# A change to a kernel

A Trainium2 kernel in raw Bass. Each change is traced through the code before it is run; then its result is given, and at the end why.

## The inputs

From the reference program:

~~~python
D_MODEL = 1024
BATCH = 1
SEQ = 1024
DEPTH = 2
DEC_BATCH = 8
DEC_SEQ = 1
PAST_LEN = 4096
PAGE_SIZE = 128
N_AB = (DEPTH + 1) // 2
N_C = DEPTH // 2
SB_HEADS = 8
SB_HEAD_DIM = 64
SB_WIDTH = SB_HEADS * SB_HEAD_DIM
SB_BLOCK = 128
SB_LOGIT_BIAS_INIT = -8.0
GDN_HEADS = 4
GDN_DK = 128
GDN_DV = 128
GDN_WIDTH = GDN_HEADS * GDN_DV
GDN_CONV_DIM = GDN_HEADS * (2 * GDN_DK + GDN_DV)
CONV_W = 4
GDN_CHUNK = 64
AB_SIZES = (SB_WIDTH, SB_WIDTH, SB_WIDTH, SB_WIDTH, GDN_CONV_DIM, GDN_WIDTH, GDN_HEADS, GDN_HEADS)
AB_IN = 4 * SB_WIDTH + GDN_CONV_DIM + GDN_WIDTH + 2 * GDN_HEADS
AB_OUT = SB_WIDTH + GDN_WIDTH
RET_HEADS = 4
RET_DK = D_MODEL // RET_HEADS
RET_DV = 2 * D_MODEL // RET_HEADS
RET_WIDTH = RET_HEADS * RET_DV
RET_CHUNK = 128
ROPE_BASE = 10000.0
C_SIZES = (RET_HEADS * RET_DK, RET_HEADS * RET_DK, RET_WIDTH, RET_WIDTH)
C_IN = 2 * RET_HEADS * RET_DK + 2 * RET_WIDTH
MEM_LEN = 256
XA_HEADS = 4
XA_HEAD_DIM = D_MODEL // XA_HEADS
NORM_EPS = 1e-6
~~~

## The kernel

This version passes the check below. Parts that the changes do not touch are left out, as marked.

~~~python
import concourse.bass as bass
import numpy as np
from concourse import mybir
from contextlib import ExitStack
from dataclasses import dataclass
D = 1024
T = 1024
S = 8
NT = T + S
MEM = 256
PAST_PAGES = 32
PAGE = 128
N_PHYS = 320
SBH, SBD = 8, 64
GH = 4
XH, XD = 4, 256
RH = 4
KT = D // 128
NCH = 3
CH = NT // NCH
CHUNK = 128
NCK = T // CHUNK
# ... lines 23 to 28 left out
AB_TILES = 33
C_Q, C_K, C_V, C_PLAIN, C_Z, C_TILES = 0, 8, 16, 32, 32, 48
# ... lines 31 to 71 left out
def retention_tables():
# ... lines 73 to 82 left out
        out[h, :, 258] = np.exp(lg[h])
# ... lines 84 to 89 stand in the diff
        return s
# ... lines 91 to 94 left out
    def early_inputs(self, sp, src, tile0):
        for kt in range(KT):
            sp.dma_start(self.y[:, kt, :], src[tile0 + kt, :, 0:CH]).then_inc(self.y_in[kt], 16)
    def early_cross(self, xq, kv, kv0, mem_k, s0, layer):
        def then(sp, t, mm_done, done, stored):
            q, kk, vt, cached = cross_views(self)
# ... lines 101 to 114 left out
    def warm(self, pe, n, bank):
        for _ in range(n):
# ... lines 117 to 126 stand in the diff
    if after_first:
        after_first()
    if n > 1:
        with eng.Fori(1, n) as i:
# ... lines 131 to 146 left out
def pair_views(k, hi, lo):
    t1 = (hi[:, 0:4, CH:2 * CH], lo[:, 0:4, CH:2 * CH])
    t2 = (k.x_halves[:, 0:4, 2 * CH:NT], k.x_halves[:, 4:8, 2 * CH:NT])
    t4 = (k.y_halves[:, 0:4, :], k.y_halves[:, 4:8, :])
    return t1, t2, t4
def quarter(k, row, col):
    return k.x[:, 4 * row:4 * row + 4, CH * col:CH * col + CH]
SEG_STD0, SEG_M1, SEG_M4, SEG_M2, SEG_M6, SEG_M5, SEG_M7, SEG_STD1, SEG_M3, SEGS = range(10)
# ... lines 155 to 160 stand in the diff
    with ExitStack() as ctx:
        def sem(name):
            return k.semaphore(k.name(name))
        raw, loaded, seen = k.raw, k.raw_in, list(k.raw_n)
        t3_words = ctx.enter_context(nc.sbuf_tensor(k.name("t3_halves"), [128, 2, 4, CH], f32r))
# ... lines 166 to 193 left out
        st_std0, st_std1, st11, st12, st21, st22 = (sem(f"stored_{n}") for n in ("s0", "s1", "11", "12", "21", "22"))
# ... lines 195 to 208 left out
        def _(sp):
            def store(i, u, cols, src, made, stored):
                sp.wait_ge(made, i + 1)
                sp.dma_start(out[2 * i + u, :, cols], src).then_inc(stored, 16)
            def store_sum(i, u, cols, src, made, gated, stored):
                if silu(i):
                    sp.wait_ge(gated, i + 1 - plain)
                else:
# ... lines 217 to 222 stand in the diff
                    sp.wait_ge(s_done, 4 * (i + 1))
                    for u in range(2):
                        sp.dma_start(raw[:, u, :], w[w0 + 2 * (i + 1) + u]).then_inc(loaded[u], 16)
                else:
                    sp.wait_ge(lo_done, nth[i, HALF_A21])
                    sp.wait_ge(s_done, 4 * (i + 1))
                    k.early_weights(sp, next_weights)
                store(i, 0, c2, o_std0, out_std0, st_std0)
                store(i, 0, c0, o11, out11, st11)
                store_sum(i, 1, c1, o22, out22, act22, st22)
# ... lines 233 to 240 stand in the diff
                for u in range(2):
# ... lines 242 to 253 left out
                if i:
# ... lines 255 to 261 stand in the diff
        @block.vector
# ... lines 263 to 319 left out
        def _(act):
# ... lines 321 to 330 left out
            def evacuate(i, seg, dst, src, stored, done):
                act.wait_ge(mm_done, SEGS * i + seg + 1)
                if i:
                    act.wait_ge(stored, 16 * i)
                act.activation(dst, src, AF.Silu if silu(i) else AF.Copy).then_inc(done, 1)
            def gate(i, o, made, done):
                if silu(i):
                    act.wait_ge(made, i + 1)
                    act.activation(o, o, AF.Silu).then_inc(done, 1)
# ... lines 340 to 345 stand in the diff
            for h in (HALF_S1, HALF_S3, HALF_A21):
                high(0, h)
            for i in range(P):
                evacuate(i, SEG_STD0, o_std0, F0, st_std0, out_std0)
# ... lines 350 to 373 left out
        def _(pe):
# ... lines 375 to 385 left out
            for i in range(P):
# ... lines 387 to 420 left out
                product(F1, a22, std_bottom, False, True).then_inc(mm_done, 1)
# ... lines 422 to 428 stand in the diff
class Pass:
    w: object
    w0: int
    load: tuple = None
    norm: tuple = None
# ... lines 434 to 439 stand in the diff
    PASS = NCH * KT
    N = PASS * len(passes)
    LOADS = [p for p in passes if p.load]
    R = len(LOADS)
    RES = PASS * R
# ... lines 445 to 449 left out
    with ExitStack() as ctx:
        def sb(name, shape, dt=f32):
            return ctx.enter_context(nc.sbuf_tensor(k.name(name), shape, dt))
        def sem(name):
            return k.semaphore(k.name(name))
        raw, loaded, w_seen = k.raw, k.raw_in, list(k.raw_n)
        y, y_in, y_seen = k.y, k.y_in, list(k.y_n)
        w_hi, w_lo = (k.w_halves[:, KT * KT * 128 * j:KT * KT * 128 * (j + 1)].rearrange("p (t n) -> p t n", t=KT)
                      for j in range(2))
        sq = sb("sq", [128, 2, CH])
        scaled_x = sb("scaled", [128, 4, CH])
# ... lines 461 to 467 stand in the diff
             "w_hi_done", "w_lo_done", "mm_done", "x_hi_done", "x_lo_done", "resid_done", "sq_done", "add_done", "sum_done",
             "log_done", "r_done", "scaled_done", "n_hi_done", "n_lo_done", "out_done", "first_high", "first_low"))
        def cols(c):
            return slice(CH * c, CH * c + CH)
# ... lines 472 to 507 left out
        def _(sp):
# ... lines 509 to 513 left out
            def inputs(q, kt):
                if q >= 1:
                    sp.wait_ge(x_lo_done, KT * (q - 1) + kt + 1)
                src, tile0 = LOADS[q // NCH].load
                sp.dma_start(y[:, kt, :], src[tile0 + kt, :, cols(q % NCH)]).then_inc(y_in[kt], 16)
            def store(n):
# ... lines 520 to 522 left out
                sp.dma_start(p.out[n % KT, :, cols(chunk_of(n))], y[:, j % 4, :]).then_inc(stored[j % 4], 16)
            def store_final(c, kt):
                sp.wait_ge(scaled_done, KT * c + kt + 1)
                sp.dma_start(final[2][kt - 1:kt + 1, :, cols(c)].rearrange("t p n -> p t n"),
                             scaled_x[:, (kt - 1) % 4:(kt - 1) % 4 + 2, :]).then_inc(stored[kt // 2 % 2], 16)
# ... lines 528 to 533 stand in the diff
                    inputs(*at)
                for m in weight_at(n):
                    weights(m)
                if restore is not None:
                    for m in restore_at(n):
                        if m >= KT:
                            sp.wait_ge(restored[m % KT], 16 * (m // KT))
# ... lines 541 to 558 left out
            if final:
# ... lines 560 to 567 stand in the diff
                act.wait_ge(loaded[m % RAW], 16 * (w_seen[m % RAW] + m // RAW + 1))
# ... lines 569 to 710 left out
        def _(pe):
# ... lines 712 to 735 left out
            for n in range(2, END):
# ... lines 737 to 744 left out
                if n % KT == 0 and n >= RES:
                    pe.wait_ge(n_lo_done, n + KT - RES)
                if n >= BANKS:
                    pe.wait_ge(*((resid_done, n - BANKS + 1) if n - BANKS < RES else (out_done, n - BANKS - RES + 1)))
                for kt in range(KT):
# ... lines 750 to 756 stand in the diff
            k.y_n[kt] += NCH * R
# ... lines 758 to 764 left out
def sb_prompt(k, ab, og, cache_k, cache_v, keep):
# ... lines 766 to 768 left out
    PAIRS = SBH // 2
    NT_ = NS * PAIRS
    NZ = 5
    ZB, OB, SB = 0, NZ, NZ + 2
# ... lines 773 to 776 left out
    pt, bias_all, qbc, pa, osT, raw, vt = keep.pt, keep.bias_all, keep.qbc, keep.a, keep.osT, keep.kq_raw, keep.vt
# ... lines 778 to 781 left out
        _, c, i = SB_STEPS[t % NS]
        return max(0, 128 * i - 512 * c)
    def top(t):
        _, c, i = SB_STEPS[t % NS]
# ... lines 786 to 789 left out
        return sum(not last_block(x) for x in range(t))
    def bias(t):
        p, u, _, _ = step(t)
        return bias_all[:, 2 * p + u:2 * p + u + 1]
    with ExitStack() as ctx:
        def sb(name, shape, dt=f32):
            return ctx.enter_context(nc.sbuf_tensor(k.name(name), shape, dt))
        def sem(name):
            return k.semaphore(k.name(name))
# ... lines 799 to 810 stand in the diff
        sp_ = sb("softplus", [128, 3, 512])
# ... lines 812 to 817 stand in the diff
        acc_done, sum_done, a_done, av_done, og_done, stored, zeroed = (
            sem(x) for x in ("acc", "sum", "a", "av", "og", "stored", "zeroed"))
        kp_in, vp_in = ([sem(f"{n}{u}") for u in range(2)] for n in ("k_pages_in", "v_pages_in"))
        (prod_done, red_done, zb_done, pzc_done, pe_done, pl_done, psp_done, suf_done, psum_done, t_done, pa_done,
         pv_done, om_done, col_done, os_done, s_gate_in, s_gated_done, s_stored) = (
# ... lines 823 to 826 left out
        def _(sp):
# ... lines 828 to 849 left out
            for p in range(PAIRS):
                for j in range(NJ):
                    if j == 2:
# ... lines 853 to 855 left out
                        if p + 1 < PAIRS:
# ... lines 857 to 859 left out
                            sp.dma_start(vt[:, 0:T], ab[AB_V + 1 + p][:, 0:T]).then_inc(v_in, 16)
# ... lines 861 to 864 left out
            sp.dma_start(s_gate[:, :, :], ab[AB_Z:AB_Z + 4, :, T:NT].rearrange("t p n -> p t n")).then_inc(s_gate_in, 16)
# ... lines 866 to 873 stand in the diff
                if p:
                    pe.wait_ge(v_in, 16 * p)
                for j in range(4):
                    t = 4 * half + j
                    last = pe.transpose(ps[:, bank, 128 * j:128 * j + 128], vt[:, t * 128:t * 128 + 128], k.c("ident"))
# ... lines 879 to 942 left out
            for p in range(PAIRS):
                last_pair, values_too, scores_too = p == PAIRS - 1, p + NW < S, p + NW + 1 < S
                for s in range(NS):
# ... lines 946 to 958 left out
                    if s in VALUES_IN_AT and not last_pair:
# ... lines 960 to 964 left out
# ... lines 965 to 971 stand in the diff
# ... lines 972 to 1170 left out
def head(k, x_t, mem_t, tables, w_ab, w_mem, gains, g_col, hi, lo, ab, mem_kv, keep):
    k.recycle()
    nc, ALU, AF, f32, f32r, ps = k.nc, k.ALU, k.AF, k.f32, k.f32r, k.ps
    N = len(HEAD_ORDER)
# ... lines 1175 to 1178 left out
    with ExitStack() as ctx:
        def sb(name, shape, dt=f32):
            return ctx.enter_context(nc.sbuf_tensor(k.name(name), shape, dt))
        def sem(name):
            return k.semaphore(k.name(name))
# ... lines 1184 to 1188 left out
        sq, sumsq, rstd = sb("sq", [128, 2, NT]), keep.vt, sb("rstd", [128, NT])
# ... lines 1190 to 1196 left out
            sem(n) for n in ("sq", "add", "sum", "log", "rstd", "y", "x_hi", "x_lo"))
# ... lines 1198 to 1347 left out
def sample_buffers(k, ctx):
    nc, f32 = k.nc, k.f32
    def sb(name, shape, dt=f32):
        return ctx.enter_context(nc.sbuf_tensor(k.name(name), shape, dt))
# ... lines 1352 to 1363 left out
def weave(k, w_ab, hi, lo, ab, cache_k, cache_v, page_table, bias, keep):
# ... lines 1365 to 1371 left out
    N = NE + TILES_A
    SUMB, CB, OB = 6, 6, 7
    pt, bias_all, qbc, a, osT = keep.pt, keep.bias_all, keep.qbc, keep.a, keep.osT
    with ExitStack() as ctx:
        def sb(name, shape, dt=f32):
            return ctx.enter_context(nc.sbuf_tensor(k.name(name), shape, dt))
        def sem(name):
            return k.semaphore(k.name(name))
# ... lines 1380 to 1390 left out
        stored = [sem(f"w_stored{n}") for n in range(2)]
# ... lines 1392 to 1589 left out
        def _(pe):
# ... lines 1591 to 1658 left out
                    values(s, j)
# ... lines 1660 to 1665 stand in the diff
    with ExitStack() as ctx:
        def sb(name, shape):
            return ctx.enter_context(nc.sbuf_tensor(k.name(name), shape, f32))
        def sem(name):
            return k.semaphore(k.name(name))
# ... lines 1671 to 1684 left out
        stored = sem("st")
        NG, NTT = NCK * GH, NCK + 1
# ... lines 1687 to 1713 left out
        def _(sp):
# ... lines 1715 to 1729 left out
            sp.dma_start(conv[NQK:N].rearrange("t p n -> p t n"), y[:, NQK:N, :]).then_inc(v_stored, 16)
# ... lines 1731 to 1736 stand in the diff
        @block.gpsimd
# ... lines 1738 to 1747 left out
        def _(pe):
            def chunk_rows(n):
                if n >= 3:
                    pe.wait_ge(row_copied, n - 2)
                for j in range(4):
                    a = 4 * n + j
                    last = pe.matmul(ps[:, 4 + n % 3, 128 * j:128 * j + 128],
# ... lines 1755 to 1761 stand in the diff
                last = pe.transpose(turned[0:n, 8 * t:8 * t + 8], raw[:, 128 * t:128 * t + n], k.c("ident")[0:8, 0:8])
            last.then_inc(transposed, 1)
            k.warm(pe, 4, 2)
# ... lines 1765 to 1926 left out
def gdn(k, ab, conv, conv_ends, og, gains, a_log, dt_bias, state_in, state_p, state_s, copies, next_weights):
    nc, ALU, AF, f32, ps = k.nc, k.ALU, k.AF, k.f32, k.ps
    NG = NCK * GH
# ... lines 1930 to 1941 stand in the diff
    assert NCK == 2 * GH
    NP = 2 * GH
    NI = NCK // 2
    LEVELS = 7
    with ExitStack() as ctx:
        def sb(name, shape):
            return ctx.enter_context(nc.sbuf_tensor(k.name(name), shape, f32))
        def sem(name):
            return k.semaphore(k.name(name))
        q, kk, v = (sb(n, [128, GH, 2 * CHUNK]) for n in ("gq", "gk", "gv"))
# ... lines 1952 to 1956 left out
        loaded, v_in, clip_done, exp_done, dec_done = (sem(n) for n in ("loaded", "v_in", "clip", "exp", "dec"))
        kk_done, qk_done, a0_done, attn_done = sem("kk"), sem("qk"), sem("a0d"), sem("attn")
        bm_done, p1_done, m1_done, p2_done, p3_done, t_done, tt_done = (
            sem(n) for n in ("bm", "p1", "m1d", "p2", "p3", "td", "ttd"))
# ... lines 1961 to 1975 stand in the diff
        qkv_in, scaled_done, decayed, rows_done, st_done, so_done, st_stored = (
            sem(n) for n in ("qkv_in", "scaled", "decayed", "rows", "st", "so", "st_st"))
        st_in = [sem(f"st_in{h}") for h in range(GH)]
        out_stored, gate_in = ([sem(f"{n}{u}") for u in range(2)] for n in ("out_st", "gate_in"))
# ... lines 1980 to 2024 left out
        def _(sp):
            def load(dst, j, i, landed):
                sp.dma_start(dst[:, :, :], conv[GH * j:GH * j + GH, :, 2 * CHUNK * i:2 * CHUNK * (i + 1)]
                             .rearrange("h p n -> p h n")).then_inc(landed, 16)
# ... lines 2029 to 2055 left out
            for i in range(NI):
# ... lines 2057 to 2069 left out
                    store_out(a)
# ... lines 2071 to 2076 stand in the diff
            store_states(3)
            sp.wait_ge(s_done, NCK + 1)
            sp.dma_start(state_p, s[:, NCK % 2]).then_inc(p_stored, 16)
# ... lines 2080 to 2089 stand in the diff
                for j in range(NP):
                    g = NP * i + j
                    last = dve.tensor_scalar(dec[:, j, :], gc_rows[:, g, :], cols[:, 0, g:g + 1], 0.0, ALU.subtract, ALU.min)
                last.then_inc(clip_done, 1)
# ... lines 2094 to 2315 left out
        def _(pe):
# ... lines 2317 to 2486 left out
            squares_sum(NCK - 1)
# ... lines 2488 to 2494 stand in the diff
    lows = KT * KT * 128
    q = [view(0, 2 * T, 2), view(4096, 2 * T, 2)]
    kk, vt = ([view(a + 2 * MEM * j, 2 * MEM, 2) for a in (lows, lows + 5120)] for j in range(2))
    cached = [view(a, 2 * D, 2) for a in (2048, lows + 1024, 6144, lows + 3072)]
# ... lines 2499 to 2504 stand in the diff
    PER = T // BT
    NBATCH = XH * PER
# ... lines 2507 to 2514 left out
    with ExitStack() as ctx:
        def sb(name, shape, dt=f32):
            return ctx.enter_context(nc.sbuf_tensor(k.name(name), shape, dt))
        def sem(name):
            return k.semaphore(k.name(name))
        q, kk, vt, cached = cross_views(k)
        v = sb("xa_v", [128, 2, MB, XD])
# ... lines 2522 to 2528 stand in the diff
        qs = sb("xs_q", [128, KT, S])
# ... lines 2530 to 2533 left out
        zt = sb("xs_zt", [NR, MEM])
# ... lines 2535 to 2541 stand in the diff
            sem(n) for n in ("q_in", "rows", "dot", "zt", "smx", "snmx", "se", "srs", "sp", "st", "spt", "pv", "om",
                             "col", "so", "so_st", "zeroed", "qt", "sel", "qr_hi", "qr_lo"))
# ... lines 2544 to 2546 left out
            return cached_in[i % NKV], 16 * (i // NKV + (i % NKV >= 2))
# ... lines 2548 to 2561 stand in the diff
                elif i >= NKV:
                    sp.wait_ge(dot_done, i - NKV + 1)
                src = mem_k[s0 + i] if i < S else mem_v[s0 + i - S]
                sp.dma_start(cached[i % NKV], src.rearrange("(b p) n -> p b n", p=128)).then_inc(cached_in[i % NKV], 16)
            def store(n):
# ... lines 2567 to 2579 stand in the diff
                    if NKV + 2 * n + j < 2 * S:
                        cache(NKV + 2 * n + j)
            store(NBATCH - 2)
            sp.wait_ge(so_done, 1)
            sp.dma_start(og[0:KT, :, T:NT].rearrange("t p n -> p t n"), so[:, :, :]).then_inc(so_stored, 16)
# ... lines 2585 to 2593 stand in the diff
                h = n // PER
                if n % PER == 0:
                    pe.wait_ge(*((head_in[h % 2], 48 * (h // 2 + h % 2)) if h else (k.head0_in, 48 * (layer + 1))))
# ... lines 2597 to 2676 left out
            def beside(n, j):
                if n < MID and j != 1:
                    rows(2 * n + j // 2)
                if n == MID and j == 0:
                    sample_weights_in()
                if n == MID and j == 1:
                    sample_weights_out()
                if (n, j) in PV_SLOTS and PV_SLOTS.index((n, j)) < S:
                    weighted(PV_SLOTS.index((n, j)))
            scores(0)
            for n in range(NBATCH):
# ... lines 2688 to 2698 left out
                beside(n, 1)
                beside(n, 2)
# ... lines 2701 to 2707 stand in the diff
                dve.wait_ge(s_done, n + 1)
# ... lines 2709 to 2742 left out
            def beside(n, j):
                if n < MID and j != 1:
                    dots(2 * n + j // 2)
                if n == MID and j == 0:
                    sample_max()
                    sample_weights()
# ... lines 2749 to 2779 left out
            def beside(n, j):
                if n == MID and j == 0:
                    act.wait_ge(snmx_done, 1)
                    act.activation(zt[:, :], ps[0:NR, 6, 0:MEM], AF.Exp, bias=snmx[:, :], scale=SCALE,
                                   accum_out=ssm[:, :]).then_inc(se_done, 1)
                if n == MID and j == 1:
                    act.wait_ge(st_done, 1)
                    act.wait_ge(zeroed, 1)
                    act.copy(spt[:, :, :, 0:XH], ps[:, 7, 0:MB * NR].rearrange("p (m s h) -> p m s h", m=MB, s=S)
                             ).then_inc(spt_done, 1)
# ... lines 2790 to 2814 left out
def rotate_part(k, pool, i, n, cs, x, t, dst, parts, rotated):
# ... lines 2816 to 2820 left out
    pool.tensor_tensor(t[:, 0], x[:, a, z], cs[:, 0, z], ALU.mult).then_inc(parts, 1)
# ... lines 2822 to 2828 stand in the diff
        pool.dma_start(x[:, :, :], cc[(C_Q, C_K)[j]:(C_Q, C_K)[j] + 2].rearrange("t p n -> p t n")).then_inc(x_in, 16)
    def part(n):
        if n % 4 == 0:
# ... lines 2832 to 2837 stand in the diff
            part(i - 1)
        if i == 4:
            for st in stored:
                pool.wait_ge(st, 16)
# ... lines 2842 to 2852 stand in the diff
    NV, NG, NSL = 3, 3, 2
    assert NCK == S
    cs, x, t, qk = tiles
    items = []
# ... lines 2857 to 2866 left out
    with ExitStack() as ctx:
        def sb(name, shape, dt=f32):
            return ctx.enter_context(nc.sbuf_tensor(k.name(name), shape, dt))
        def sem(name):
            return k.semaphore(k.name(name))
# ... lines 2872 to 2875 left out
        so = word(1280, 1024).rearrange("p (s n) -> p s n", s=S)
        sq2, sq1 = (word(2304 + 256 * j, 256).rearrange("p (u n) -> p u n", u=2) for j in range(2))
        so_all = word(2816, DV * S).rearrange("p (s d) -> p d s", d=DV)
        rc = sb("ret_c", [128, RH, RETC_W])
        vt = sb("ret_vt", [128, NV, DV, 128])
# ... lines 2881 to 2887 stand in the diff
        v_hi, v_lo = sb("rs_v_hi", [128, 512], k.f32r), sb("rs_v_lo", [128, 512], k.f32r)
# ... lines 2889 to 2894 stand in the diff
        i_done, in_done, kt_done, kz_done, vt_done, v_done, qx_done, o_done, ds_done, s_done = (
            sem(n) for n in ("i", "inner", "kt", "kz", "vt", "v", "qx", "o", "ds", "s"))
        sq_done, sq2_done, sq1_done, ss_done, log_done, r_done, gr_done, out_done = (
            sem(n) for n in ("sq", "sq2", "sq1", "ss", "log", "r", "gr", "out"))
        rows_done, scaled, new_done, so_done, so_rows_done, all_done, all_copied = (
            sem(n) for n in ("rows", "scaled", "new", "so", "so_rows", "so_all", "so_copied"))
# ... lines 2901 to 2916 left out
        def _(sp):
# ... lines 2918 to 2929 left out
            def state(g):
# ... lines 2931 to 2945 left out
            sp.dma_start(vs[:, :, :, :], cc[C_V:C_V + 4 * RH, :, T:NT].rearrange("(h t) p n -> p h t n", h=RH)).then_inc(vs_in, 16)
            sp.dma_start(rc[:, :, :], ret_const.rearrange("h p n -> p h n")).then_inc(c_in, 16)
            state(0)
            values(1)
            gates(0)
# ... lines 2951 to 2956 stand in the diff
                if g + NV < G:
                    values(g + NV)
                if g + NSL < G:
                    state(g + NSL)
# ... lines 2961 to 2969 left out
                if g % NCK == NCK - 1:
                    sp.wait_ge(s_done, 2 * g + 2)
                    sp.dma_start(state_p[g // NCK].rearrange("t p n -> p t n"), s[:, (g + 1) % 2]).then_inc(p_stored, 16)
            for item in items_at(G) + items_at(G + 1):
# ... lines 2974 to 2981 stand in the diff
                pe.wait_ge(vs_in, 16)
                for h in range(RH):
                    for d in range(DV):
# ... lines 2985 to 3100 left out
                squares_sum(item, G)
# ... lines 3102 to 3108 stand in the diff
                if h:
                    dve.wait_ge(rotated, 8 * h)
                if h >= 2:
                    dve.wait_ge(so_done, NCK * (h - 1))
                dve.tensor_scalar(ks[:, h % 2], k_of(h)[:, :, T:NT], XD ** -0.5, None, ALU.mult).then_inc(ks_done, 1)
                dve.tensor_copy(qz[:, h % 2, :, :, 0], q_of(h)[:, :, T:NT]).then_inc(qz_done, 1)
# ... lines 3115 to 3298 left out
            def load(h, j):
                n = 8 * (h - 1) + 4 * j
                if n:
                    pool.wait_ge(rotated, n)
                t0 = (C_Q, C_K)[j] + 2 * h
                pool.dma_start(x[:, :, :], cc[t0:t0 + 2].rearrange("t p n -> p t n")).then_inc(x_in, 16)
# ... lines 3305 to 3334 left out
G_MIX, G_XA, G_FINAL, G_GDN, G_RET, G_W = 0, 16, 32, 40, 41, 45
def trunk_program(nc, ins, outs, upto=99):
# ... lines 3337 to 3341 left out
    def name(x):
        count[0] += 1
        return f"{x}_{count[0]}"
    k.name = name
    with ExitStack() as ctx:
        def scratch(n, shape):
            return nc.dram_tensor(n, shape, f32, kind="Internal").ap()
        ab = scratch("ab", (AB_TILES, 128, NT))
        cc = scratch("cc", (C_TILES, 128, NT))
        og = scratch("og", (16, 128, NT))
        xq = scratch("xq", (KT, 128, NT))
        conv = scratch("conv", (12, 128, NT))
# ... lines 3354 to 3357 left out
        gains = ctx.enter_context(nc.sbuf_tensor("gains_sb", [128, G_W], f32))
        k.sb_mask, k.consts = sb_mask, consts
        k.c = lambda n: consts[:, CONST[n][0]:CONST[n][1]]
        def halves(tokens):
            hi = nc.sbuf_tensor(name("in_hi"), [128, KT, tokens], k.f32r)
            lo = nc.sbuf_tensor(name("in_lo"), [128, KT, tokens], k.f32r)
# ... lines 3364 to 3374 left out
        with nc.sbuf_tensor("residual_halves", [128, KT, NT], k.f32r) as k.x_halves:
            pass
        x = ctx.enter_context(nc.sbuf_tensor("residual", [128, KT, NT], f32))
        k.x, k.sumsq = x, ctx.enter_context(nc.sbuf_tensor("sumsq", [128, NT], f32))
        k.raw, k.raw_n = ctx.enter_context(nc.sbuf_tensor("w_raw", [128, 2, KT * 128], f32)), [0, 0]
        k.raw_in, k.cached_early = ([nc.alloc_semaphore(f"{n}{u}") for u in range(2)] for n in ("raw_in", "cached_early"))
        k.y_in, k.y_n = [nc.alloc_semaphore(f"in_raw{kt}") for kt in range(KT)], [0] * KT
# ... lines 3382 to 3387 stand in the diff
            (outs["conv_p"], ab[AB_QKV:AB_QKV + 12, :, T - 3:T])], (ins["w_oab"], 0))
        if upto < 5:
            return
        with nc.sbuf_tensor("in_raw_halves", [128, KT, CH], k.f32r) as k.y_halves:
            pass
        k.y = ctx.enter_context(nc.sbuf_tensor("in_raw", [128, KT, CH], f32))
        with nc.sbuf_tensor("w_halves", [128, 2 * KT * KT * 128], k.f32r) as k.w_halves:
            pass
        k.w_words = ctx.enter_context(nc.sbuf_tensor("w_words", [128, 2 * KT * KT * 128], f32))
        def project_out(*passes, **options):
            a, b = halves(NT)
            with a as hi, b as lo:
                chain(k, passes, hi, lo, **options)
        def queries(layer):
            return Pass(ins["w_xq"], KT * layer, norm=(gains, G_XA + KT * layer), out=xq)
        def attention_next(layer):
            return {"next_weights": (ins["w_xo"], KT * layer),
                    "then": k.early_cross(xq, outs["mem_kv_t"], 16 * layer, ins["mem_k"], S * layer, layer)}
        def cross_attention(layer):
# ... lines 3407 to 3413 stand in the diff
        tiles = rotary_tiles(k)
        a, b = halves(NT)
        with a as hi, b as lo:
            chain(k, (attended(0), Pass(ins["w_c"], 0, norm=(gains, G_MIX + KT), out=cc)), hi, lo, ready=True,
# ... lines 3418 to 3424 stand in the diff
        project_out(Pass(ins["w_oc"], 0, load=(og, 0)), Pass(ins["w_oc"], KT, load=(og, KT)), queries(1), ready=True, restore=xs,
                    **attention_next(1))
        cross_attention(1)
        project_out(attended(1), final=(gains, G_FINAL, outs["y_t"]), ready=True)
def weight_tiles(w):
    kk, f = w.shape
# ... lines 3431 to 3440 left out
def kernel(**inputs):
# ... lines 3442 to 3445 left out
    ins = {n: nc.dram_tensor(f"in_{n}", arrays[n].shape, mybir.dt.from_np(arrays[n].dtype), kind="ExternalInput").ap()
# ... lines 3447 to 3453 left out
def layout(inputs):
# ... lines 3455 to 3457 left out
    q, kk, v, z, qkv, gz, ga, gb = (w[:, cuts[j]:cuts[j + 1]] for j in range(8))
# ... lines 3459 to 3468 left out
    a["w_oab"] = weight_tiles(i["w_out_ab"][0])
# ... lines 3470 to 3474 left out
    cols = [i["norm_mix_g"].reshape(16, 128), i["norm_xa_g"].reshape(16, 128), i["norm_final_g"].reshape(8, 128),
            i["gdn_norm_g"].reshape(1, 128), i["ret_norm_g"].reshape(4, 128)]
# ... lines 3477 to 3492 left out
    kv, vv = from_tiles(got["sb_k_t"]), from_tiles(got["sb_v_t"])
# ... lines 3494 to 3504 left out
~~~

## The check

Each version is built for the chip and then run in the instruction-level simulator with its race detector on. The run must end, and the outputs must be finite and agree with the reference within bounds. A version can fail by a data race, a semaphore race, a deadlock, NaN or inf, wrong values, a read of memory that it has not written, or a refusal by the build. The simulator fills memory that was never written with NaN and refuses most reads of bytes that still belong to an earlier tile.

## Change 1, to the kernel above

~~~diff
--- before.py
+++ after.py
@@ -84,6 +84,7 @@
     return out
 class Kit:
     used = ()
+    under_way = ()
     def semaphore(self, name):
         s = self.nc.alloc_semaphore(name)
         self.used = (*self.used, s)
@@ -117,10 +118,16 @@
             pe.matmul(self.ps[:, bank, :], self.c("ident"), self.consts[:, 0:512], start=True, stop=True)
     def recycle(self, most=100):
         if len(self.used) > most:
+            under_way = tuple(s for s, _ in self.under_way)
+            self.nc.clear_and_free_semaphores([s for s in self.used if not any(s is x for x in under_way)])
             self.nc.all_engine_barrier()
-            self.nc.clear_and_free_semaphores(list(self.used))
-            self.nc.all_engine_barrier()
-            self.used = ()
+            self.used = under_way
+    def take_under_way(self):
+        stores, self.under_way = self.under_way, ()
+        return stores
+def landed(eng, stores):
+    for stored, value in stores:
+        eng.wait_ge(stored, value)
 def seq(eng, n_tiles, body, after_first=None):
     n = n_tiles // 2
     body(0, True, (0, 1))
@@ -155,6 +162,7 @@
 HALF_A11, HALF_A12, HALF_A22, HALF_S2, HALF_S1, HALF_S3, HALF_A21, HALF_S4, HALVES = range(9)
 def linear(k, w, w0, n_tiles, hi, lo, funcs, out, next_weights, beside):
     k.recycle()
+    stage_before = k.take_under_way()
     nc, ALU, AF, f32, f32r, ps = k.nc, k.ALU, k.AF, k.f32, k.f32r, k.ps
     assert n_tiles % 2 == 0
     P = n_tiles // 2
@@ -217,6 +225,7 @@
                     sp.wait_ge(made, i + 1)
                 sp.dma_start(out[2 * i + u, :, cols], src).then_inc(stored, 16)
             c0, c1, c2 = (slice(CH * c, CH * c + CH) for c in range(NCH))
+            landed(sp, stage_before)
             for i in range(P):
                 if i + 1 < P:
                     sp.wait_ge(lo_done, nth[i, HALF_A21])
@@ -233,8 +242,7 @@
                 store_sum(i, 1, c0, o21, out21, act21, st21)
                 store(i, 1, c2, o_std1, out_std1, st_std1)
                 store_sum(i, 0, c1, o12, out12, act12, st12)
-            for stored in (st_std0, st_std1, st11, st12, st21, st22):
-                sp.wait_ge(stored, 16 * P)
+            k.under_way = tuple((stored, 16 * P) for stored in (st_std0, st_std1, st11, st12, st21, st22))
         @block.gpsimd
         def _(pool):
             def sums(i):
@@ -255,7 +263,7 @@
                     pool.wait_ge(lo_done, nth[i - 1, HALF_S4])
                 pool.wait_ge(s_done, n + 2)
                 pool.tensor_tensor(f4, r12, f2, ALU.subtract).then_inc(s_done, 1)
-            later = beside(pool, (st_std0, st_std1, st11, st12, st21, st22))
+            later = beside(pool, stage_before, (st_std0, st_std1, st11, st12, st21, st22))
             for i in range(P):
                 sums(i)
                 later(i)
@@ -340,6 +348,7 @@
             high(0, HALF_A11)
             high(0, HALF_A12)
             high(0, HALF_A22)
+            landed(act, stage_before)
             act.copy(t4[0], quarter(k, 1, 0)).then_inc(t4_hi, 1)
             high(0, HALF_S2)
             act.copy(t3[0], quarter(k, 0, 1)).then_inc(t3_hi, 1)
@@ -422,7 +431,7 @@
                 pe.wait_ge(lo_done, nth[i, HALF_S4])
                 pe.wait_ge(out22, i + 1)
                 product(E, s1_s4, b22, False, True, more=True).then_inc(mm_done, 1)
-            k.warm(pe, 3, 7)
+            k.warm(pe, 1, 7)
         for u in range(2):
             k.raw_n[u] += n_tiles // 2
 @dataclass
@@ -434,6 +443,7 @@
     out: object = None
 def chain(k, passes, hi, lo, final=None, ready=False, next_weights=None, then=None, spill=None, restore=None, cold=1):
     k.recycle()
+    stage_before = k.take_under_way()
     nc, ALU, AF, f32, f32r, ps = k.nc, k.ALU, k.AF, k.f32, k.f32r, k.ps
     BANKS, SUM_BANK = 6, 6
     RAW = 2
@@ -461,7 +471,7 @@
         rstd = sb("rstd", [128, 2, CH])
         stored = [sem(f"stored{u}") for u in range(4)]
         spilled = [sem(f"spilled{c}") for c in range(NCH)]
-        restored = [sem(f"restored{kt}") for kt in range(KT)]
+        restored = [sem(f"restored{kt}") for kt in range(KT)] if restore is not None else None
         pre_done, t_hi_done, t_lo_done = (sem(n) for n in ("t_words", "t_hi", "t_lo"))
         (hi_done, lo_done, mm_done, x_hi_done, x_lo_done, resid_done, sq_done, add_done, sum_done, log_done, r_done, scaled_done,
          n_hi_done, n_lo_done, out_done, first_high, first_low) = (sem(n) for n in (
@@ -528,6 +538,7 @@
             if not ready:
                 for kt in range(KT):
                     inputs(0, kt)
+            landed(sp, stage_before)
             for n in range(END):
                 at = load_at(n)
                 if at:
@@ -560,8 +571,7 @@
                 for u in range(2):
                     sp.wait_ge(stored[u], 16 * NCH * KT // 4)
             elif R < len(passes):
-                for u in range(4):
-                    sp.wait_ge(stored[u], 16 * (N - RES) // 4)
+                k.under_way = tuple((stored[u], 16 * (N - RES) // 4) for u in range(4))
         @block.scalar
         def _(act):
             def high(m):
@@ -750,7 +760,7 @@
                     product(n, kt)
             if not final:
                 pe.wait_ge(out_done, N - RES - 4)
-                k.warm(pe, 2, (N + 1) % BANKS)
+                k.warm(pe, 1, (N + 1) % BANKS)
         for u in range(RAW):
             k.raw_n[u] += KT * len(passes) // RAW
         for kt in range(KT):
@@ -799,12 +809,12 @@
         ks = sb("k_stack", [128, 2, 2, T], f32r)
         qh = sb("q_hi", [128, 2, 2, T], f32r)
         ql = sb("q_lo", [128, 2, 2, T], f32r)
-        gate, gated = sb("gate", [128, T]), sb("gated", [128, T])
+        gate = sb("gate", [128, T])
         kp, vp = sb("k_pages", [128, 2, G * 512]), sb("v_pages", [128, 2, G * 512])
         prod = sb("prod", [128, G * 512])
         pz, pzc, psp = sb("page_z", [128, W]), sb("page_zc", [128, W]), sb("page_softplus", [128, W])
         suf, om = sb("page_suffix", [128, 2, W]), sb("page_masked", [128, 512])
-        s_gate, s_gated = sb("sample_gate", [128, 4, S]), sb("sample_gated", [128, 4, S])
+        s_gate = sb("sample_gate", [128, 4, S])
         vtok = sb("vtok", [128, 2, T // 128, 128])
         ident_r, mask_r = (sb(n, [128, 128], f32r) for n in ("ident_r", "mask_r"))
         zc = sb("zc", [128, 3, 512])
@@ -812,6 +822,8 @@
         acc = sb("later_blocks", [128, 4, 512])
         zeros = sb("zeros", [128, 128])
         a = sb("a", [128, 4, 512])
+        sb("gap", [128, 4252])
+        gated, s_gated = sb("gated", [128, T]), sb("sample_gated", [128, 4, S])
         raw_in, kh_done, qh_done, prepared = ([sem(f"{n}{u}") for u in range(2)] for n in ("raw_in", "kh", "qh", "prep"))
         v_in, gate_in, tables_done, vt_done, vtok_done = (sem(x) for x in ("v_in", "gate_in", "tables", "vt_done", "vtok"))
         z_done, zc_done, e_done, l_done, sp_done = (sem(x) for x in ("z", "zc", "e", "l", "sp"))
@@ -866,8 +878,7 @@
             sp.wait_ge(s_gated_done, 1)
             sp.dma_start(og[0:4, :, T:NT].rearrange("t p n -> p t n"), s_gated[:, :, :]).then_inc(s_stored, 16)
             store(PAIRS - 1)
-            sp.wait_ge(stored, 16 * PAIRS)
-            sp.wait_ge(s_stored, 16)
+            k.under_way = ((stored, 16 * PAIRS), (s_stored, 16))
         @block.tensor
         def _(pe):
             def transpose_values(p, half, bank):
@@ -965,7 +976,7 @@
                         transpose_values(p + 1, half, OB)
             av(NT_ - 2)
             av(NT_ - 1)
-            k.warm(pe, 4, ZB)
+            k.warm(pe, 1, ZB)
         @block.vector
         def _(dve):
             def prepare(p, u):
@@ -1660,6 +1671,7 @@
             columns(NW - 1)
 def gdn_front(k, ab, conv, conv_w, conv_buf, conv_s, a_log, dt_bias, beta, cols, gs, gc_rows):
     k.recycle()
+    attended = k.take_under_way()
     nc, ALU, AF, f32, ps = k.nc, k.ALU, k.AF, k.f32, k.ps
     N, NQK, TAPS, GROUP = 3 * GH, 2 * GH, 4, 2
     HALVES = T // 512
@@ -1731,6 +1743,7 @@
             for t in range(NQK):
                 sp.wait_ge(y_done, t + 1)
                 sp.dma_start(conv[t], y[:, t, :]).then_inc(stored, 16)
+            landed(sp, attended)
             sp.wait_ge(stored, 16 * NQK)
             sp.wait_ge(v_stored, 16)
             sp.wait_ge(tail_stored, 16)
@@ -1755,7 +1768,7 @@
                                      g[:, a // GH, a % GH:a % GH + 1].broadcast_to((128, 128)), k.c("tri"),
                                      start=True, stop=True)
                 last.then_inc(row_done, 1)
-            k.warm(pe, 1, 2)
+            k.warm(pe, 2, 2)
             pe.wait_ge(gates_in, 16)
             for t in range(NTT):
                 n = min(128, NT - 128 * t)
@@ -1930,12 +1943,12 @@
     with ExitStack() as ctx:
         def sb(name, shape):
             return ctx.enter_context(nc.sbuf_tensor(k.name(name), shape, f32))
+        gc_rows = sb("gc_rows", [128, NG, 128])
         beta = sb("beta", [128, NCK + 1, GH])
         cols = sb("cols", [128, 4, NG])
         gs = sb("gs", [128, 2, GH * S])
-        with nc.sbuf_tensor(k.name("gc_rows"), [128, NG, 128], f32) as gc_rows:
-            gdn_front(k, ab, conv, *conv_ends, a_log, dt_bias, beta, cols, gs, gc_rows)
-            gdn_delta(k, conv, og, gains, ab, beta, cols, gs, gc_rows, state_in, state_p, state_s, copies, next_weights)
+        gdn_front(k, ab, conv, *conv_ends, a_log, dt_bias, beta, cols, gs, gc_rows)
+        gdn_delta(k, conv, og, gains, ab, beta, cols, gs, gc_rows, state_in, state_p, state_s, copies, next_weights)
 def gdn_delta(k, conv, og, gains, ab, beta, cols, gs, gc_rows, state_in, state_p, state_s, copies, next_weights):
     k.recycle()
     nc, ALU, AF, f32, ps = k.nc, k.ALU, k.AF, k.f32, k.ps
@@ -1961,15 +1974,15 @@
         kt_done, vt_done, kbe_done, kd_done, vb_done, w_done, u_done, wc_done, uc_done, er_done, qe_done = (
             sem(n) for n in ("kt", "vt", "kbed", "kd", "vbd", "w", "u", "wc", "uc", "er", "qe"))
         copied = sem("copied")
-        s = sb("state", [128, 2, GH, 128])
         se = sb("state_decayed", [128, GH, 128])
         vn = sb("v_new", [128, 2, GH, 128])
         gate = sb("gdn_gate", [128, 2, GH, CHUNK])
-        r, out = (sb(n, [128, 2, GH, 128]) for n in ("gn_r", "gn_out"))
+        r = sb("gn_r", [128, 2, GH, 128])
         sq, y = (sb(n, [128, GH, 128]) for n in ("gn_sq", "gn_y"))
         st = sb("sample_states", [128, GH, S, 128])
         qkv = sb("sample_qkv", [128, 3 * GH, S])
         kbs, vbs = sb("sample_k_scaled", [128, GH, S]), sb("sample_v_scaled", [128, GH, S])
+        s, out = sb("state", [128, 2, GH, 128]), sb("gn_out", [128, 2, GH, 128])
         s_done, ws_done, vn_done, ds_done, se_done, o_done, p_stored = (
             sem(n) for n in ("s", "ws", "vn", "ds", "se", "o", "p_st"))
         sq_done, ss_done, log_done, r_done, y_done, out_done = (sem(n) for n in ("sq", "ss", "log", "r", "y", "out"))
@@ -2071,6 +2084,11 @@
                 if i + 1 < NI:
                     sp.wait_ge(vt_done, i + 1)
                     load(v, 2, i + 1, v_in)
+            sp.wait_ge(clip_done, NI)
+            sp.wait_ge(er_done, NI)
+            sp.wait_ge(out_stored[0], 16 * 2)
+            sp.wait_ge(out_stored[1], 16)
+            k.early_inputs(sp, og, 0)
             store_out(NCK - 3)
             store_states(2)
             store_out(NCK - 2)
@@ -2080,10 +2098,8 @@
             store_out(NCK - 1)
             store_out(NCK)
             sp.wait_ge(copied, 16 * len(copies))
-            sp.wait_ge(p_stored, 16)
             sp.wait_ge(st_stored, 16 * GH)
-            sp.wait_ge(out_stored[0], 16 * (NCK // 2 + 1))
-            sp.wait_ge(out_stored[1], 16 * (NCK // 2))
+            k.under_way = ((p_stored, 16), (out_stored[0], 16 * (NCK // 2 + 1)), (out_stored[1], 16 * (NCK // 2)))
         @block.vector
         def _(dve):
             def decay(i):
@@ -2488,7 +2504,7 @@
             samples_output(3)
             squares_sum(NCK)
             pe.wait_ge(y_done, NCK - 1)
-            k.warm(pe, 3, 7)
+            k.warm(pe, 1, 7)
 def cross_views(k):
     def view(a, n, t):
         return k.w_words[:, a:a + n].rearrange("p (t n) -> p t n", t=t)
@@ -2499,6 +2515,7 @@
     return q, kk, vt, cached
 def cross_attend(k, xq, kv, kv0, mem_k, mem_v, s0, og, layer):
     k.recycle()
+    stage_before = k.take_under_way()
     nc, ALU, AF, f32, f32r, ps = k.nc, k.ALU, k.AF, k.f32, k.f32r, k.ps
     NB = 4
     BT = NB * 128
@@ -2522,7 +2539,6 @@
         p = sb("xa_p", [128, 2, NB, MEM])
         pt = sb("xa_pt", [128, 2, MB, BT])
         mx, nmx, sm, rs = (sb(n, [128, 2, NB]) for n in ("xa_mx", "xa_nmx", "xa_sum", "xa_rs"))
-        o = sb("xa_o", [128, 2, 2, BT])
         head_in, stored = ([sem(f"{n}{u}") for u in range(2)] for n in ("head_in", "stored"))
         (vt_done, v_done, s_done, mx_done, nmx_done, e_done, rs_done, p_done, t_done, pt_done, o_done, oc_done) = (
             sem(n) for n in ("vt", "v", "s", "mx", "nmx", "e", "rs", "p", "t", "pt", "o", "oc"))
@@ -2535,7 +2551,8 @@
         smx, snmx, ssm, srs = (sb(n, [NR, 1]) for n in ("xs_mx", "xs_nmx", "xs_sum", "xs_rs"))
         spt = sb("xs_pt", [128, MB, S, NR + XH])
         om = sb("xs_masked", [2 * NR, HALF])
-        so = sb("xs_o", [128, KT, S])
+        sb("gap", [128, 5452])
+        o, so = sb("xa_o", [128, 2, 2, BT]), sb("xs_o", [128, KT, S])
         cached_in = [sem(f"cached{j}") for j in range(NKV)]
         (q_in, rows_done, dot_done, zt_done, smx_done, snmx_done, se_done, srs_done, sp_done, st_done, spt_done,
          pv_done, om_done, col_done, so_done, so_stored, zeroed, qt_done, sel_done, qr_hi_done, qr_lo_done) = (
@@ -2548,14 +2565,15 @@
         block = ctx.enter_context(nc.Block())
         @block.sync
         def _(sp):
-            def head(h):
+            def head_keys(h):
                 u = h % 2
                 if h >= 2:
                     sp.wait_ge(s_done, PER * (h - 1))
                     sp.wait_ge(vt_done, h - 1)
-                for dst, src in ((q, xq[2 * h:2 * h + 2, :, 0:T]), (kk, kv[kv0 + 2 * h:kv0 + 2 * h + 2]),
-                                 (vt, kv[kv0 + 8 + 2 * h:kv0 + 8 + 2 * h + 2])):
+                for dst, src in ((kk, kv[kv0 + 2 * h:kv0 + 2 * h + 2]), (vt, kv[kv0 + 8 + 2 * h:kv0 + 8 + 2 * h + 2])):
                     sp.dma_start(dst[u], src.rearrange("t p n -> p t n")).then_inc(head_in[u], 16)
+            def head_queries(h):
+                sp.dma_start(q[h % 2], xq[2 * h:2 * h + 2, :, 0:T].rearrange("t p n -> p t n")).then_inc(head_in[h % 2], 16)
             def cache(i):
                 if i >= S + NKV:
                     sp.wait_ge(pv_done, i - S - NKV + 1)
@@ -2567,13 +2585,16 @@
                 sp.wait_ge(oc_done, n + 1)
                 sp.dma_start(og[2 * (n // PER):2 * (n // PER) + 2, :, BT * (n % PER):BT * (n % PER) + BT]
                              .rearrange("t p n -> p t n"), o[:, n % 2]).then_inc(stored[n % 2], 16)
+            head_keys(1)
+            landed(sp, stage_before)
             sp.dma_start(qs[:, :, :], xq[:, :, T:NT].rearrange("t p n -> p t n")).then_inc(q_in, 16)
-            head(1)
+            head_queries(1)
             cache(2)
             cache(3)
             for n in range(NBATCH):
                 if n % PER == 1 and (n + 1) // PER + 1 < XH:
-                    head((n + 1) // PER + 1)
+                    head_keys((n + 1) // PER + 1)
+                    head_queries((n + 1) // PER + 1)
                 if n >= 2:
                     store(n - 2)
                 for j in range(2):
@@ -2585,9 +2606,7 @@
             store(NBATCH - 1)
             sp.wait_ge(stored[0], 16 * (NBATCH // 2))
             k.early_inputs(sp, og, 0)
-            sp.wait_ge(so_stored, 16)
-            for u in range(2):
-                sp.wait_ge(stored[u], 16 * (NBATCH // 2))
+            k.under_way = ((stored[1], 16 * (NBATCH // 2)), (so_stored, 16))
         @block.tensor
         def _(pe):
             def scores(n):
@@ -2701,7 +2720,7 @@
             columns()
             outputs(NBATCH - 1)
             pe.wait_ge(e_done, NB * NBATCH)
-            k.warm(pe, 3, 0)
+            k.warm(pe, 1, 0)
         @block.vector
         def _(dve):
             def maxima(n):
@@ -2822,7 +2841,7 @@
     pool.tensor_tensor(t[:, 1], x[:, b, z], cs[:, 1, z], ALU.mult).then_inc(parts, 1)
     pool.wait_ge(parts, 2 * n + 2)
     pool.tensor_tensor(dst[:, half, z], t[:, 0], t[:, 1], op).then_inc(rotated, 1)
-def first_rotation(k, pool, stored, cc, rope, tiles):
+def first_rotation(k, pool, stage_before, stored, cc, rope, tiles):
     cs, x, t, qk = tiles
     table, x_in, parts, rotated = (k.semaphore(k.name(n)) for n in ("table", "rot_in", "rot_products", "rotated"))
     def load(j):
@@ -2832,6 +2851,9 @@
             pool.wait_ge(x_in, 16 * (n // 4 + 1))
         rotate_part(k, pool, n % 4, n, cs, x, t, qk[n // 4], parts, rotated)
     def later(i):
+        if i == 0:
+            landed(pool, stage_before)
+            load(0)
         if i == 1:
             pool.wait_ge(table, 16)
         if 1 <= i <= 8:
@@ -2842,11 +2864,11 @@
             pool.wait_ge(rotated, 4)
             load(1)
     pool.dma_start(cs[:, :, :], rope).then_inc(table, 16)
-    load(0)
     return later
 ROTATE_AT = ((0,), (1, 2), (3,), (4,), (5,), (6,), (7,), ())
 def retention(k, cc, og, gains, ret_const, state_in, state_p, state_s, tiles):
     k.recycle(40)
+    stage_before = k.take_under_way()
     nc, ALU, AF, f32, ps = k.nc, k.ALU, k.AF, k.f32, k.ps
     G = RH * NCK
     DV = 4
@@ -2881,7 +2903,7 @@
         v = sb("ret_v", [128, 2, 512])
         s = sb("ret_s", [128, 2, 2, 512])
         gate, gate_s = sb("ret_gate", [128, NG, DV, 128]), sb("ret_gate_s", [128, RH, DV, S])
-        sq, gr, out = (sb(n, [128, 2, DV, 128]) for n in ("ret_sq", "ret_gr", "ret_out"))
+        sq, gr = (sb(n, [128, 2, DV, 128]) for n in ("ret_sq", "ret_gr"))
         r = sb("ret_r", [128, 2, 128])
         vs, ks = sb("rs_v", [128, RH, DV, S]), sb("rs_k", [128, 2, 2, S])
         sel = sb("rs_sel", [128, 2, S, 128], k.f32r)
@@ -2889,6 +2911,7 @@
         qz = sb("rs_q_blocks", [128, 2, 2, S, 32])
         old = sb("rs_old", [128, NSL, 2, 512])
         new = sb("rs_new", [128, 2, 2, 512])
+        out = sb("ret_out", [128, 2, DV, 128])
         c_in, vs_in, gate_s_in, p_stored = sem("c_in"), sem("vs_in"), sem("gate_s_in"), sem("p_stored")
         v_in, gate_in, old_in = ([sem(f"{n}{u}") for u in range(m)] for n, m in (("v_in", NV), ("gate_in", NG), ("old", NSL)))
         out_stored, new_stored = ([sem(f"{n}{u}") for u in range(2)] for n in ("out_st", "new_st"))
@@ -2951,6 +2974,7 @@
             state(1)
             gates(1)
             values(2)
+            landed(sp, stage_before)
             sp.dma_start(gate_s[:, :, :, :], cc[C_Z:C_Z + 4 * RH, :, T:NT].rearrange("(h t) p n -> p h t n", h=RH)
                          ).then_inc(gate_s_in, 16)
             for g in range(G):
@@ -2974,8 +2998,8 @@
                 store_out(item)
             sp.wait_ge(p_stored, 16 * RH)
             for u in range(2):
-                sp.wait_ge(out_stored[u], 16 * sum(i % 2 == u for i in range(len(items))))
                 sp.wait_ge(new_stored[u], 16 * (G // 2))
+            k.under_way = tuple((out_stored[u], 16 * sum(i % 2 == u for i in range(len(items)))) for u in range(2))
         @block.tensor
         def _(pe):
             def sample_values():
@@ -3102,7 +3126,7 @@
             samples_by_feature(RH - 1)
             for item in items_at(G + 1):
                 squares_sum(item, G)
-            k.warm(pe, 3, 7)
+            k.warm(pe, 1, 7)
         @block.vector
         def _(dve):
             def head(h):
@@ -3382,6 +3406,8 @@
         k.head0_in = nc.alloc_semaphore("head0_in")
         if upto < 4:
             return
+        with nc.sbuf_tensor("in_raw_early", [128, KT, CH], f32) as k.y:
+            pass
         gdn(k, ab, conv, (ins["conv_w"], ins["gdn_conv"], outs["conv_s"]), og, gains, ins["a_log"], ins["dt_bias"], ins["gdn_state"], outs["gdn_p"], outs["gdn_s"], [
             (x[:, :, :], ins["x_t"].rearrange("t p n -> p t n")),
             (outs["sb_k_t"], ab[AB_K:AB_K + 4]), (outs["sb_v_t"], ab[AB_V:AB_V + 4]),
@@ -3407,7 +3433,7 @@
             cross_attend(k, xq, outs["mem_kv_t"], 16 * layer, ins["mem_k"], ins["mem_v"], S * layer, og, layer)
         def attended(layer):
             return Pass(ins["w_xo"], KT * layer, load=(og, 0))
-        project_out(Pass(ins["w_oab"], 0, load=(og, 0)), queries(0), cold=3, **attention_next(0))
+        project_out(Pass(ins["w_oab"], 0, load=(og, 0)), queries(0), ready=True, **attention_next(0))
         cross_attention(0)
         if upto < 6:
             return
@@ -3418,7 +3444,7 @@
                   next_weights=(ins["w_c"], KT), spill=xs)
             linear(k, ins["w_c"], KT, C_TILES - KT, hi, lo, ((C_PLAIN - KT, AF.Copy), (C_TILES - C_PLAIN, AF.Silu)),
                    cc[KT:C_TILES], (ins["w_oc"], 0),
-                   lambda pool, stored: first_rotation(k, pool, stored, cc, ins["rope"], tiles))
+                   lambda pool, *stores: first_rotation(k, pool, *stores, cc, ins["rope"], tiles))
         retention(k, cc, og, gains, ins["ret_const"], ins["ret_state"], outs["ret_p"], outs["ret_s"], tiles)
         if upto < 7:
             return
~~~

### Trace

1. Hunks in order.
- `Kit`: new `under_way`. `recycle` clears every used semaphore except those under way, then has one barrier. `take_under_way` and `landed` are new.
- `linear`: takes `stage_before`; `landed` on sp and on act; the final store waits become `k.under_way`; `beside` gets one more argument; warm 3→1.
- `chain`: takes stores, `landed(sp)`, `restored` only with `restore`, final waits become `under_way`, warm 2→1.
- `sb_prompt`: `gated` and `s_gated` move behind a `gap` of 4252 words; final waits become `under_way`; warm 4→1.
- `gdn_front`: takes and lands `attended`; warm 1→2. `gdn`: `gc_rows` is allocated first.
- `gdn_delta`: `s`, `out` move last; `early_inputs` from `og`; some waits become `under_way`; warm 3→1.
- `cross_attend`: `o`, `so` behind a gap of 5452 words; `head` split into keys and queries; `landed`; `under_way`; warm 3→1.
- `first_rotation`: `load(0)` moves into `later(0)`. `retention`: `landed`, `out` last, `under_way`, warm 3→1.
- Trunk: `in_raw_early`; the first chain gets `ready=True` and no `cold=3`; the lambda takes `*stores`.

2. Semaphore clearing. Is a clear now ahead of some engine's last wait? The leading barrier is gone. Stages also ran back to back whenever `len(self.used) <= most`, with their SBUF and PSUM reused, so the end of `nc.Block()` has to order the engines already; its code is not printed. The clear then follows the block, and `all_engine_barrier()` separates it from reuse of the freed numbers. For DMA increments still pending, each removed wait must reappear in `under_way`:
- linear: all six.
- chain: four `stored`.
- sb_prompt: `stored`, `s_stored`.
- gdn_delta: `p_stored` and both `out_stored`; `st_stored` and `copied` are still waited.
- cross_attend: `stored[1]`, `so_stored`; `stored[0]` is still waited before `early_inputs`.
- retention: both `out_stored`; the others are still waited.
None is lost.

3. Life of an exempt semaphore. `self.used = under_way` keeps it in `used`; the new stage takes it, waits through `landed`, and a later `recycle` clears it after that block. If no recycle happens, it simply stays in `used`. `gdn_delta` takes nothing, but `gdn_front` has taken `attended` and sets no new value, so it inherits an empty tuple. The takers after gdn_delta, chain, cross_attend, linear and retention all call `take_under_way`. Closed.

4. `early_inputs(sp, og, 0)` in gdn_delta. It reads `og` tiles 0 to 7, tokens 0 to 343. Tiles 0 to 3 come from sb_prompt: gdn_front's `landed(sp, attended)` covers them. Tiles 4 to 7 need chunks 0, 1, 2 (tokens 0 to 383). The waits are 32 on `out_stored[0]` (chunks 0, 2) and 16 on `out_stored[1]` (chunk 1).
Can chunk 4's store help meet 32, or chunk 3's meet 16? The next store after the loop is `store_out(NCK - 3)`, chunk 5, so chunks 0 to 4 are issued. `out` has two slots. Chunk 4 can be written only after chunk 2's store has released slot 0, and chunk 3 only after chunk 1's. Those slot waits are in left-out lines, but slot reuse requires them. So 32 holds before chunk 4's store is issued and no mixture can meet it. The Trainium skill's DMA page warns of shared semaphores with two stores in flight; that situation does not arise here.

5. Where those bytes land. `in_raw_early` is 8·344·4 = 11008 B at the stack top, released at once. `gdn` then places `gc_rows` first there: 32·128·4 = 16384 B, so `k.y` lies wholly inside it. Its visible reader is the clip, `dve.tensor_scalar(dec..., gc_rows...)`, counted by `clip_done`. The other wait is `er_done`, whose producer is left out. Both are waited to NI = 4 before the DMA. After gdn's ExitStack closes, `in_raw_halves` and then `in_raw` take the same stack top, so the address and shape match. `k.y_in[kt]` gains 16 for the first load and `ready=True` drops `inputs(0, kt)`; with `y_n` at 0 the counts agree with `k.y_n[kt] += NCH * R`.

6. Deadlock from that wait? sp pauses before chunk 5's store. Outputs up to chunk 6 need only stores up to chunk 4. The last v load, for i = 3, is issued in the loop at i = 2. `er` of pair 3 needs at most the buffers of pair 2, chunks 4 and 5. So `clip_done` and `er_done` can reach 4 without sp; no cycle is visible.

7. Buffers still being read by stores in the next stage. First chain after gdn: sp lands before its weight loop, so weights beyond the early two, and all products needing them, come after. Only `y`, the first weight halves, and `hi`/`lo` of columns 0 to 343 can be written sooner. `hi` and `lo` take 2·8·1032·4 = 66048 B behind 11008 + 65536, ending 142592 B above the base. `s` and `out` now come last in gdn_delta, after `gc_rows`, `gq/gk/gv`, 16384 B of `st` and many left-out buffers. Their exact offset cannot be formed; the move to the end goes the right way.

8. Retention to chain. `out` follows printed buffers: vt 6144, v 4096, s 8192, gate 6144, sq and gr 8192, sel 8192, v_hi/v_lo 4096, qz 4096, old 8192, new 8192 make 65536; rc, at least 259·4·4 = 4144, takes it past 66048, so it lies past `hi`/`lo`. The chain's own `sq`, `scaled`, `rstd` follow products that need later weights, hence after `landed`. Closed.

9. Cross-attention and sb_prompt gaps. 5452 words are 21808 B; with v 4096, p and pt 16384, zt 1024, spt 2304, om 2048 and small tiles about 48 KB stand before `o`, plus left-out buffers. Whether that clears 66048 depends on lines 2530 to 2533. In sb_prompt the gap moves `gated` up by 17008 B; gdn_front's buffers, and the space totals, are not fully printed. A gap is never read, so unwritten bytes there do no harm.

10. Chain's staged output `y[:, j % 4, :]`. Linear overwrites those bytes through `t4[0]`, which is `y_halves[:, 0:4]`; `landed(act, stage_before)` stands directly before `act.copy(t4[0], ...)`. In cross_attend, `early_inputs` rewrites `k.y` on sp, after `landed(sp)`. Closed.

11. DRAM reads moved. `later(0)` lands on pool and then loads `cc` tiles 0, 1, written by the chain. In retention, loads before `landed` read head 0's gates (`cc` 32 to 35) and values (16 on). At linear's end only pair i = 19, tiles 46 and 47, can be in flight, since evacuating pair 19 waits for `stored >= 16 * i`. `gate_s` reads all of C_Z and follows `landed`. In cross_attend, `qs` and `head_queries(1)` follow `landed`, while `head_keys(1)` reads `mem_kv_t`, not the chain's output.

12. Counts and names. `head_in[u]` still receives three increments of 16 per head, so the wait `48 * (h // 2 + h % 2)` holds. The head ≥ 2 guards run in `head_keys` before `head_queries` on the same sp. The arguments of `beside` match `first_rotation`. `restored` is read under `if restore is not None`. Fewer warm matmuls change no result; gdn_front's second goes to the same bank 2.

13. Weighing. No printed line fails. The riskiest new access is the early DMA into `in_raw_early` over `gc_rows`, closed by `sp.wait_ge(clip_done, NI)` and `sp.wait_ge(er_done, NI)`. What remains is a possible data race by overlap of an in-flight store buffer, or no space from the gaps, both resting on unseen sizes. The forecast is a pass.

Verdict before the run: it passes the check (chance of passing: 73 in 100).

### Result

The version read memory that it had not written, or went out of bounds.

~~~text
RuntimeError: Attempt to read data for sbuf tensor in_raw (id: 127) accessed memory that's potentially conflicting with
  - in_raw_early (line 3409, 
~~~

## Trying a fix

The message, cut after `(line 3409, `, says a read through `in_raw` (id: 127) met bytes belonging to `in_raw_early`, the tensor allocated at line 3409. In `gdn_delta`, `k.early_inputs(sp, og, 0)` writes through `k.y`, then `in_raw_early`. After `gdn`, the trunk rebinds `k.y` to a new tensor, `in_raw`. The first chain, with `ready=True`, loads nothing through that tensor before reading it. Step 5 matched address and shape, 8*344*4 = 11008 B, but missed that the simulator tracks the tensor too. The repair needs one handle for the DMA and every later reader, with the space still reserved. Keeping `k.y` on `in_raw_early`, with `in_raw` holding the bytes, adds no space; keeping the early tensor allocated through `gdn` would. `k.y_halves` is likewise used after its release.

~~~diff
--- before.py
+++ after.py
@@ -3417,5 +3417,5 @@
         with nc.sbuf_tensor("in_raw_halves", [128, KT, CH], k.f32r) as k.y_halves:
             pass
-        k.y = ctx.enter_context(nc.sbuf_tensor("in_raw", [128, KT, CH], f32))
+        ctx.enter_context(nc.sbuf_tensor("in_raw", [128, KT, CH], f32))
         with nc.sbuf_tensor("w_halves", [128, 2 * KT * KT * 128], k.f32r) as k.w_halves:
             pass
~~~

The early DMA, the first chain and all later uses of `k.y` now name the tensor that was written, while `in_raw` keeps the same 11008 B from being given away. No count, wait or space total changes. The kernel already uses released handles such as `k.x_halves`, so the form should be accepted. The risk is a second fault after the first chain's read: an in-flight store overlapping a later buffer, resting on unseen sizes. Chance of passing: 80 in 100.

The patched version passed the check.

The run bears out that, for this check, writer and reader must share one tensor here; the patched version was not run on a chip. If `in_raw_early` and `in_raw` start at one address, as step 5 takes it, the instructions are unchanged and the patch only quiets the check. `in_raw` becomes a placeholder, so the reservation holds only while the addresses coincide. The early load and its overlap stay, and no wait is added.

## Why change 1 failed

The rule that decides the case, that in most reads bytes must be read through the tensor that wrote them, comes from the check's statement and the message. Before the change, the first chain was not `ready`, so it loaded `inputs(0, kt)` itself, through the same `k.y` that it then read.

At equal addresses a chip would read the landed data if the chain waits on `y_in`, which counts it; that wait stands in left-out lines, the addresses are not printed and no chip execution is shown.

The trace in hindsight. Step 5 went wrong in taking equal addresses for equal tensors. The printed hunk and the kernel text after it showed two `nc.sbuf_tensor` calls with `k.y` bound anew between the DMA and the chain. Asking under which name the bytes were written would have found it before the run.

Step 13 picked the right bytes as riskiest, but it looked at the DMA's write, not at the later read that was refused, and tested only the `gc_rows` overlap; `clip_done` and `er_done` order that reuse and say nothing of ownership. Its remaining doubts, a race or no space, missed the class, and its "No printed line fails" was false.

The patched version retains the deferred stores and the early load.

To carry over. When a DMA is moved ahead of the stage that consumes it, check that writer and reader go through the same allocated tensor: a second allocation at the same address is another tensor to this check, however well the semaphores order the bytes.
